# A change to a kernel

A Trainium2 kernel in Tile for eight cores. Each change is traced through the code before it is run; then its result is given, and at the end why.

## The inputs

From the reference program:

~~~python
D_MODEL = 2048
BATCH = 1
SEQ = 128
DEPTH = 2
DEC_BATCH = 1
DEC_SEQ = 512
PAST_LEN = 128
GRID_W = 64
N_DIR = 2
EPS = 1e-6
ROPE_BASE = 10000.0
GLA_HEADS = 6
GLA_DK = 64
GLA_DV = 128
GLA_WIDTH = GLA_HEADS * GLA_DV
GLA_QK_WIDTH = GLA_HEADS * GLA_DK
GLA_LORA = 16
GLA_CHUNK = 64
GLA_GATE_NORM = 16.0
GLA_LOG_DECAY_MIN = -1.0
CM_GROUPS = 4
CM_GROUP_DIM = 128
CM_WIDTH = CM_GROUPS * CM_GROUP_DIM
CM_CHUNK = 128
RW_HEADS = 12
RW_HEAD_DIM = 64
RW_WIDTH = RW_HEADS * RW_HEAD_DIM
RW_DECAY_LORA = 64
RW_ICLR_LORA = 64
RW_GN_EPS = 64e-5
MIX_WIDTH = GLA_WIDTH + CM_WIDTH + RW_WIDTH
SPLIT_SIZES = (GLA_QK_WIDTH, GLA_QK_WIDTH, GLA_WIDTH, GLA_WIDTH, GLA_LORA,
               CM_WIDTH, CM_WIDTH, CM_WIDTH,
               RW_WIDTH, RW_WIDTH, RW_WIDTH, RW_WIDTH, RW_DECAY_LORA, RW_ICLR_LORA)
IN_WIDTH = 7056
kernel_name = 'hybrid_gla_chunkmlp_rwkv7_dit_step'
_first_inputs = setup_float32
_narrow_inputs = setup_float32
~~~

The reference program's inputs, by name, type and shape, before any split over the cores:

~~~text
x_prompt: bfloat16 [1, 128, 2048]
x_sample: bfloat16 [1, 512, 2048]
state_gla: bfloat16 [1, 2, 2, 6, 64, 128]
state_rwkv: bfloat16 [1, 2, 2, 12, 64, 64]
c: bfloat16 [1, 2048]
c_ctx: bfloat16 [2048]
w_mod: bfloat16 [2, 2048, 6144]
b_mod: bfloat16 [2, 6144]
norm_w: bfloat16 [2, 2048]
w_in: bfloat16 [2, 2048, 7056]
w_out: bfloat16 [2, 2048, 2048]
gla_a2: bfloat16 [2, 2, 16, 384]
gla_a_bias: bfloat16 [2, 2, 384]
gla_norm_w: bfloat16 [2, 768]
cm_norm_w: bfloat16 [2, 512]
cm_ws: bfloat16 [2, 4, 128, 128]
cm_bs: bfloat16 [2, 4, 128]
rw_w0: bfloat16 [2, 2, 768]
rw_w2: bfloat16 [2, 2, 64, 768]
rw_a0: bfloat16 [2, 2, 768]
rw_a2: bfloat16 [2, 2, 64, 768]
rw_kk: bfloat16 [2, 768]
rw_ka: bfloat16 [2, 768]
rw_rk: bfloat16 [2, 12, 64]
rw_gn_w: bfloat16 [2, 768]
final_norm_w: bfloat16 [2048]
~~~

## The kernel

This version passes the check below. Parts that the changes do not touch are left out, as marked.

~~~python
import numpy as np
import ml_dtypes
from contextlib import ExitStack
from concourse import mybir
import concourse.bass as bass
ACT = mybir.ActivationFunctionType
ALU = mybir.AluOpType
BF = mybir.dt.bfloat16
F32 = mybir.dt.float32
I32 = mybir.dt.int32
NCORE = 8
T = 640
NT = 5
NCH = 10
C0 = float(np.exp(-0.5))
SEGS = ((0, 0, 128), (1, 128, 640))
HSEGS = (((0, 0, 128), (1, 128, 384)), ((1, 384, 640),))
HALF = ((0, 384), (384, 640))
TILES = (1, 2, 0, 3)
FW = (6, 7, 2, 3, 4, 5, 8, 9)
def input_shard_spec():
    return {}
def _consts():
# ... lines 24 to 50 left out
    mm = m % 64
# ... lines 52 to 60 left out
    row, col = t // 64, t % 64
# ... lines 62 to 78 left out
    return arr.astype(ml_dtypes.bfloat16), off
def kernel(tc, ins, outs):
    with ExitStack() as es:
        _build(es, tc, ins, outs)
def _build(es, tc, ins, outs):
    nc = tc.nc
    es.enter_context(nc.allow_low_precision(reason="bf16 data"))
    GR = [list(range(NCORE))]
# ... lines 87 to 90 left out
    big = es.enter_context(tc.sbuf_pool(name="bigs", bufs=1))
# ... lines 92 to 95 left out
    tp = es.enter_context(tc.sbuf_pool(name="tp", bufs=2))
# ... lines 97 to 100 left out
    def tab(vals):
        e = vals[0]
        slope = vals[1] - vals[0]
        if slope:
            e = e + slope * pid
        for j in range(1, 8):
            d = vals[j] - vals[j - 1] - slope
            if d:
                e = e + d * ((pid + (8 - j)) >> 3)
        return nc.s_assert_within(e, min(vals), max(vals), skip_runtime_bounds_check_because="a table over the 8 core indices") if not isinstance(e, int) else e
    def PB(w="R", dt=F32):
        return pb.tile([128, 1024 if dt == F32 else 2048], dt, name="pb" + w)
    def PS(dt=F32):
        return psm.tile([128, 512 if dt == F32 else 1024], dt, name="pst")
    def V(t, lo, n):
        return t[:, lo:lo + n]
    mm = nc.tensor.matmul
    arr, off = _consts()
    cdram = nc.inline_tensor(arr)
    CW = arr.shape[1]
    C = cst.tile([128, CW], BF, name="C")
    CE = off["cent"][0]
    nc.sync.dma_start(out=C[:, 0:CE], in_=cdram[:, 0:CE])
    def cc_(k, lo=0, n=None):
        o, w = off[k]
        return C[:, o + lo:o + (w if n is None else lo + n)]
    ident = cc_("ident")
# ... lines 128 to 135 left out
    MK = cst.tile([128, 4], F32, name="MK")
    R = list(range(8))
# ... lines 138 to 142 left out
    prm = cst.tile([128, 128], BF, name="prm")
    nc.vector.memset(prm[:], 0.0)
    ROW = {}
    rr = [0]
    def addrow(name, n, at=None):
        if at is not None:
            rr[0] = at
        ROW[name] = rr[0]
        rr[0] += n
        return ROW[name]
    def load_wmod(l, parts, r_=None):
        v = ins["w_mod"][l].rearrange("(kt p) n -> p kt n", p=128)
        r_ = {} if r_ is None else r_
        for s in parts:
            t = wm_p.tile([128, 16, 256], BF, name="wmod")
            nc.sync.dma_start(out=t[:], in_=v[:, :, bass.ds(256 * pid + 2048 * s, 256)])
            r_[s] = t
        return r_
    def two(v):
        return v.rearrange("r (a n) -> r a n", n=64)
    def pair_rows(v, r0, n):
        w = v.rearrange("r (g n) -> r g n", n=64)
        nc.sync.dma_start(out=prm[r0:r0 + n, :].rearrange("r (a n) -> r a n", a=2), in_=w[:, bass.ds(pid, 2, step=4), :])
    xin = st.tile([128, 2, T], BF, name="rh")[:].rearrange("p a b -> p (a b)").rearrange("p (t n) -> p t n", t=NT)
# ... lines 167 to 201 left out
    PR = cst.tile([128, 128], F32, name="PR")
    def after(ins, anchor):
        if anchor:
            tc.add_manual_dep(ins.ins, anchor[-1].ins.name,
                              mybir.DependencyInfo(mybir.DependencyClass.NoSync, mybir.DependencyReason.DATA),
                              reason="spread over the solve")
    def prm_t(lo, hi_, anchor=()):
        pp_ = PS(BF)
        after(nc.tensor.transpose(pp_[:, 0:hi_ - lo], prm[lo:hi_, :], ident[lo:hi_, lo:hi_]), anchor)
        nc.vector.tensor_copy(PR[:, lo:hi_], pp_[:, 0:hi_ - lo])
    prm_t(0, 32)
    def col(name, i=0):
        r = ROW[name] + i
        return PR[:, r:r + 1]
    t4 = [0, 0, 0, 0, 1, 1, 1, 1]
    oG = [0 if c < 6 else c - 5 for c in R]
    def offs(a, second):
        return tab([a + 64 * c for c in R]), tab(second)
    WSPEC = {
# ... lines 221 to 235 left out
    WORD = ["WA", "LO", "K", "R", "V", "QK", "GV", "RG", "GG"]
    def load_win(l, names, d=None, gate=None):
        v = ins["w_in"][l].rearrange("(kt p) n -> p kt n", p=128)
        d = {} if d is None else d
        for nm in names:
            t = wp.tile([128, 16, 16 if nm == "LO" else 128], BF, name="w" + nm)
# ... lines 242 to 250 left out
    def load_wout(l, gate=None):
        t = wp.tile([128, 8, 2, 256], BF, name="wout")
        v = ins["w_out"][l]
        if gate is not None:
            gate(t)
        cs = bass.ds(256 * pid, 256)
        nc.sync.dma_start(out=t[:, 0:6, 1, :], in_=v[0:768, cs].rearrange("(s p) n -> p s n", p=128))
        nc.sync.dma_start(out=t[:, 6:8, 1, :], in_=v[768:1024, cs].rearrange("(s p) n -> p s n", p=128))
        nc.sync.dma_start(out=t[0:64, :, 0, :], in_=v[1280:1792, cs].rearrange("(s p) n -> p s n", p=64))
        nc.sync.dma_start(out=t[64:128, 0:4, 0, :], in_=v[1024:1280, cs].rearrange("(s p) n -> p s n", p=64))
        nc.sync.dma_start(out=t[64:128, 4:8, 0, :], in_=v[1792:2048, cs].rearrange("(s p) n -> p s n", p=64))
        return t
    def load_small(l, eng):
        return load_small2(l, eng, load_small1(l, eng))
    def load_small1(l, eng):
        d = {}
        W2 = wp2.tile([128, 2, 128], BF, name="W2")
        A2 = wp2.tile([128, 2, 128], BF, name="A2")
# ... lines 269 to 276 left out
        GA2 = wp2.tile([128, 2, 64], BF, name="GA2")
# ... lines 278 to 282 left out
    def load_small2(l, eng, d):
        BSG = wp2.tile([128, 128], BF, name="BSG")
# ... lines 285 to 287 left out
        BSR = wp2.tile([128, 128], BF, name="BSR")
        eng.dma_start(out=BSR[:], in_=ins["cm_bs"][l, gR, :].to_broadcast([128, 128]))
        WS = t1p.tile([128, 2, 128], BF, name="WS")
        eng.dma_start(out=WS[:, 0, :], in_=ins["cm_ws"][l, gG, :, :].rearrange("a i j -> (a i) j"))
        eng.dma_start(out=WS[:, 1, :], in_=ins["cm_ws"][l, gR, :, :].rearrange("a i j -> (a i) j"))
        SI = t1p.tile([128, 2, 128], BF, name="SI")
# ... lines 294 to 297 left out
        SGI = wp2.tile([128, 128], BF, name="SGI")
# ... lines 299 to 303 left out
    def derive(l, d, anchor=()):
        derive1(l, d, anchor)
        derive2(l, d, anchor)
    def derive1(l, d, anchor=()):
        PC = wp2.tile([128, 16], F32, name="PC")
# ... lines 309 to 317 left out
        RKB = wp2.tile([128, 128], BF, name="RKB")
# ... lines 319 to 321 left out
    def derive2(l, d, anchor=()):
        WS, SI, BSG, BSR = d["WS"], d["SI"], d["BSG"], d["BSR"]
        p = PS(BF)
        WST = wp2.tile([128, 2, 128], BF, name="WST")
# ... lines 326 to 331 left out
        SIT = wp2.tile([128, 2, 128], BF, name="SIT")
# ... lines 333 to 336 left out
    xT = cst.tile([128, 2, T], F32, name="xT")
# ... lines 338 to 343 left out
    sc_t = cst.tile([128, 32], F32, name="sc_t")
    nc.scalar.activation(sc_t[:], PR[:, cr:cr + 32], ACT.Tanh, scale=0.5)
    nc.vector.tensor_scalar(sc_t[:], sc_t[:], 0.5, 0.5, ALU.mult, ALU.add)
    SC = cst.tile([128, 2, 16], BF, name="SC")
    nc.vector.tensor_tensor(SC[:].rearrange("p a k -> p (a k)"), sc_t[:], PR[:, cr:cr + 32], ALU.mult)
    MOD = [cst.tile([128, 6, 2], F32, name=f"mod{l}") for l in range(2)]
    def modulation(l, wmod, parts, alloc=lambda: PB("G")):
        M = MOD[l]
# ... lines 352 to 365 left out
    def rsqrt_small(ps, n, scale, eps, op=ALU.add):
        xs = tp.tile([128, 10], F32, name="rs_x")
        it = tp.tile([128, 10], I32, name="rs_i")
        y = tp.tile([128, 10], F32, name="rs_y")
        tt = tp.tile([128, 10], F32, name="rs_t")
# ... lines 371 to 379 left out
    def rsqrt_act(ps, n, scale, eps_ap):
        xs = tp.tile([128, 10], F32, name="rq_x")
        y = tp.tile([128, 10], F32, name="rq_y")
        nc.scalar.activation(xs[:, 0:n], ps, ACT.Sqrt, scale=scale, bias=eps_ap)
        nc.vector.reciprocal(y[:, 0:n], xs[:, 0:n])
        return y
    def stats(pieces, nh, rhs_n, which=None):
        p = PB(which) if which else PS()
        for t in range(NT):
            for i, (sq, rhs) in enumerate(pieces):
                mm(p[:, t * nh:(t + 1) * nh], lhsT=sq[:, t * 128:(t + 1) * 128], rhs=rhs,
                   start=i == 0, stop=i == len(pieces) - 1)
        return p[:, 0:NT * nh]
    def bcast(y, nh, which="R"):
        w = 128 // nh
        yb_ = tp.tile([128, 10], BF, name="ybf")
        nc.vector.tensor_copy(yb_[:, 0:NT * nh], y[:, 0:NT * nh])
        p = PB(which)
        for t in range(NT):
            for h in range(nh):
                mm(p[h * w:(h + 1) * w, t * 128:(t + 1) * 128], lhsT=yb_[:, t * nh + h:t * nh + h + 1].to_broadcast([128, w]),
                   rhs=ident, start=True, stop=True)
        return p[:, 0:T]
    def gather(dst, src, pat, tag):
        with tc.collective(replica_groups=GR, shared_outs=[dst], sems=1) as cc:
            (recv,) = cc.sems
            inc = cc.remote_dma_broadcast_einops(dst, src, remote_sem=recv, repeat=pat)
            cc.wait_inc(recv, inc, acquire=[dst])
    def rms(tag):
        sq = [sb("xsq0"), sb("xsq1")]
        for a, b in HALF:
            for j in range(2):
                nc.scalar.activation(sq[j][:, a:b], xT[:, j, a:b], ACT.Square)
        p = stats([(sq[0], cc_("ones", 0, 1)), (sq[1], cc_("ones", 0, 1))], 1, 1)
        mine = tp.tile([128, NT], F32, name="ssm")
        every = tp.tile([128, 8, NT], F32, name="sse")
        nc.vector.tensor_copy(mine[:], p)
        gather(every[:], mine[:], "R p j -> S p R j", tag)
        if tag == "r0":
            dum = tp.tile([128, 1], F32, name="dum")
            nc.scalar.activation(dum[:], sq[1][:, T - 1:T], ACT.Sqrt)
        return every
    def rms_b(every, gate=None):
        tot = tp.tile([128, NT], F32, name="sst")
        nc.vector.tensor_reduce(tot[:], every[:].rearrange("p r j -> p j r"), mybir.AxisListType.X, ALU.add)
        if gate is not None:
            gate(tot)
        y = rsqrt_act(tot[:], NT, 1.0 / 2048.0, EPS[:, 0:1])
        return bcast(y, 1)
    MT = cst.tile([128, 2, NCH, 128], BF, name="MT")
    nc.gpsimd.memset(MT[:], 0.0)
    SSB = cst.tile([128, 2, NCH, 128], BF, name="SSB")
    nc.gpsimd.memset(SSB[:, 1], 0.0)
    ZB = cst.tile([128, 128], BF, name="ZB")
    nc.gpsimd.memset(ZB[:], 0.0)
    SH = cst.tile([128, 2, 80], BF, name="SH")
    nc.gpsimd.memset(SH[:], 0.0)
    nc.gpsimd.memset(SH[64:65, 0, :], 1.0)
    nc.gpsimd.memset(SH[0:32, 1, :], 1.0)
    EPS = cst.tile([128, 2], F32, name="EPS")
    nc.gpsimd.memset(EPS[:, 0:1], 1e-6)
    nc.gpsimd.memset(EPS[:, 1:2], 64e-5)
    lnq = cst.tile([128, 1], F32, name="lnq")
    nc.gpsimd.memset(lnq[:], float(np.log(0.125)))
    hlast = []
    def make_h(l, M, bc, gate2=None):
        hT = big.tile([128, 8, 2, T], BF, name="xch")
        h = st.tile([128, 2, T], BF, name="OM")
        for j in range(2):
            tmp = sb("htmp", dt=F32) if j == 0 else sk("NG", (128, NCH, 128))[:].rearrange("p c n -> p (c n)").bitcast(F32)
            nc.vector.tensor_tensor(tmp[:], xT[:, j, :], bc, ALU.mult)
            for cd, a, b in SEGS:
                if j == 0:
                    nc.scalar.activation(h[:, j, a:b], tmp[:, a:b], ACT.Identity, scale=M[:, 2 + j, cd:cd + 1],
                                         bias=M[:, j, cd:cd + 1])
                else:
                    hlast.append(nc.vector.tensor_scalar(h[:, j, a:b], tmp[:, a:b], M[:, 2 + j, cd:cd + 1],
                                                         M[:, j, cd:cd + 1], ALU.mult, ALU.add))
        dum = tp.tile([128, 1], F32, name="dum")
        nc.scalar.activation(dum[:], h[:, 0, T - 1:T], ACT.Tanh)
        with tc.collective(replica_groups=GR, shared_outs=[hT[:]], sems=2) as cc:
            for j in range(2):
                cc.remote_dma_broadcast_einops(hT[:, :, j, :], h[:, j, :], remote_sem=cc.sems[j], repeat="R p f -> S p R f")
            for j in range(2):
                cc.wait_inc(cc.sems[j], 16, acquire=[hT[:, :, j, :]])
        if gate2 is not None:
            gate2(h)
        return hT, h
    KTO = list(range(0, 16, 2)) + list(range(1, 16, 2))
    def gproj(hT, w, n, which, step=4, anchor=()):
        p = PB(which)
        for i, kt in enumerate(KTO):
            for a, b in ((0, 512), (512, T)):
                m_ = mm(p[0:n, a:b], lhsT=w[:, kt, 0:n], rhs=hT[:, kt // 2, kt % 2, a:b], start=i == 0, stop=i == 15)
                if i % step == 0 and a == 0:
                    after(m_, anchor)
            if i % step == step - 1:
                yield
        return p[0:n, 0:T]
    def shp(t, shape):
        if len(shape) == 2:
            return t[:]
        if len(shape) == 3:
            return t[:].rearrange("p (a b) -> p a b", a=shape[1])
        return t[:].rearrange("p (a b c) -> p a b c", a=shape[1], b=shape[2])
    def sb(name, shape=(128, T), dt=BF):
        if dt == F32:
            return shp(rf.tile([128, T], F32, name="rf"), shape)
        return shp(roR.tile([128, T], BF, name="roR"), shape)
    def sg(name, shape=(128, T)):
        return shp(roG.tile([128, T], BF, name="roG"), shape)
    def sk(name, shape=(128, T), dt=BF):
        return st.tile(list(shape), dt, name=name)
    def acp(out, in_):
        nc.scalar.activation(out, in_, ACT.Copy)
    def vcp(out, in_):
        nc.vector.tensor_copy(out, in_)
    ps_ = [slice(0, 64), slice(64, 128)]
    tri = [cc_("tri", 256 * d, 256) for d in range(2)]
    def silu_gate(p, tg, g, o):
        nc.scalar.activation(tg, p, ACT.Tanh, scale=0.5)
        nc.scalar.activation(g, p, ACT.Copy, scale=0.5)
        nc.vector.scalar_tensor_tensor(o, tg, 1.0, g, ALU.add, ALU.mult)
    def cm(vT, sqs, wst, bs, nw, rows, vcols, vt, out, u):
        y = rsqrt_small(stats(sqs, 1, 1, "G"), NT, 1.0 / 128.0, 1e-6)
        yield
        p = PB("G", BF)
        for t in range(NT):
            nc.tensor.transpose(p[:, t * 128:(t + 1) * 128], vT[:, t * 128:(t + 1) * 128], ident)
        nc.vector.tensor_tensor(vt, p[:, 0:T].rearrange("p (t n) -> p t n", n=128),
                                y[:, 0:NT].unsqueeze(2).to_broadcast([128, NT, 128]), ALU.mult)
        yield
        p = PB("G")
        for t in range(NT):
            mm(p[rows, t * 128:(t + 1) * 128], lhsT=vt[:, t, vcols], rhs=wst, start=True, stop=True)
        nc.vector.scalar_tensor_tensor(out[rows, :].rearrange("p (t n) -> p t n", n=128),
                                       p[rows, 0:T].rearrange("p (t n) -> p t n", n=128), nw[rows, :],
                                       bs[rows, :].unsqueeze(1).to_broadcast([bs[rows, :].shape[0], NT, 128]),
                                       ALU.mult, ALU.add)
        nc.vector.tensor_tensor(out[rows, :], out[rows, :], u[rows, :], ALU.mult)
        yield
    hi = slice(64, 128)
    def layer(l, hT, h_own, W, S, M, wm, wm_next, mid=None, pre=None, gate=None):
        PC = S.get("PC")
        OMT = sk("OM", (128, 2, T))
        OM = [OMT[:, 0, :], OMT[:, 1, :]]
        SM = sk("SM", (128, 256))
        k, r, v, kkn, bon, rg = sk("k"), sk("r"), sk("v"), sk("kkn"), sk("bon"), sk("rg")
        ALS = sk("ALS", (128, 2, T))
        box = {}
        def run(g):
            while True:
                try:
                    next(g)
                except StopIteration as e:
                    return e.value
        def glgen():
            p = yield from gproj(hT, W["QK"], 128, "G")
            yield
            qk = sk("qk")
            acp(qk[:], p)
            p = PB("G")
            for t in range(NT):
# ... lines 543 to 545 left out
            ez = sg("ez")
            nc.scalar.activation(ez[:], p[:, 0:T], ACT.Exp, scale=-1.0)
            nc.scalar.activation(ez[:], ez[:], ACT.Ln, bias=1.0)
            la = sg("la", (128, NT, 128))
            nc.vector.tensor_scalar(la.rearrange("p t n -> p (t n)"), ez[:], -1.0 / 16.0, -1.0, ALU.mult, ALU.max)
            yield
            p = yield from gproj(hT, W["GV"], 128, "G")
            yield
            gv = sk("gv")
            acp(gv[:], p)
            VG = sg("VG", (128, NT, 128))
            p = PB("G")
# ... lines 558 to 562 left out
            eb, enb = sg("eb"), sg("enb")
            eg = sk("eg", (128, NCH), F32)
            pv = p[:, 0:T].rearrange("p (c i) -> p c i", i=64)
            for d in range(2):
# ... lines 567 to 608 left out
            KTT = sg("KTT", (128, NT, 128))
# ... lines 610 to 614 left out
            NG = sk("NG", (128, NCH, 128))
# ... lines 616 to 628 left out
            SG = sk("SG", (128, NCH, 128))
            for d in range(2):
                for first, n in ((0, 2), (2, 8)):
# ... lines 632 to 636 left out
                    else:
                        nc.gpsimd.tensor_copy(SG[ps_[d], order[0], :], S["SGI"][ps_[d], :])
                    for i, c in enumerate(order):
                        if i + 1 < n:
                            dst = SG[ps_[d], order[i + 1], :]
                        elif first == 0:
                            dst = SM[ps_[d], 128:256]
                        else:
                            continue
                        nc.vector.scalar_tensor_tensor(dst, SG[ps_[d], c, :], eg[ps_[d], c:c + 1], NG[ps_[d], c, :],
                                                       ALU.mult, ALU.add)
                    yield
            og, osq = sg("og"), sg("osq")
# ... lines 650 to 659 left out
            pv = p[:].rearrange("p (q x) -> p q x", q=2)[:, :, 0:320].rearrange("p q (t n) -> p t q n", n=64)
            vcp(og.rearrange("p (t q n) -> p t q n", q=2, n=64), pv)
            nc.scalar.activation(osq.rearrange("p (t q n) -> p t q n", q=2, n=64), pv, ACT.Square)
            yield
            y = rsqrt_small(stats([(osq, cc_("ones", 0, 1))], 1, 1, "G"), NT, 1.0 / 128.0, 1e-6)
            on = sg("on")
            nc.vector.scalar_tensor_tensor(on[:], og[:], PC[:, 6:7], bcast(y, 1, "G"), ALU.mult, ALU.mult)
# ... lines 667 to 669 left out
            yield
            cmg = sg("cmo")
            yield from cm(qk, [(sqv, cc_("ones", 0, 1))], S["WST"][:, 0, :], S["BSG"], PC[:, 7:8], slice(0, 128),
                          slice(0, 128), sg("cmvt", (128, NT, 128)), cmg, gv)
            nc.vector.tensor_tensor(on[:], on[:], cmg[:], ALU.add)
            while not box.get("GG"):
                next(rgn, None)
                yield
            nc.vector.tensor_tensor(OM[1], on[:], gg[:], ALU.mult)
            OT = big.tile([128, 8, 2, T], BF, name="xch")
            box["OT"] = OT
            gather(OT[:, :, 1, :], OM[1], "R p f -> S p R f", f"og{l}")
            yield
            sq1, sq2 = sg("cms1"), sg("cms2")
            nc.vector.tensor_tensor(sq1[hi, :], k[hi, :], k[hi, :], ALU.mult)
            nc.vector.tensor_tensor(sq2[hi, :], v[hi, :], v[hi, :], ALU.mult)
            yield
            cmo = sg("cmo2")
            yield from cm(k, [(sq1[hi, :], cc_("ones", 0, 1)[hi, :]), (sq2[hi, :], cc_("ones", 0, 1)[hi, :])],
                          S["WST"][:, 1, :], S["BSR"], PC[:, 5:6], hi, hi, sg("cmvt", (128, NT, 128)), cmo, r)
            box["cmo"] = cmo
            yield
            if wm_next is not None:
                modulation(l + 1, wm_next, (1,))
                yield
                derive(l + 1, late["S1"], anchor)
        gg = sk("gg")
        anchor = []
        def rgen():
            for nm, o in (("GG", gg), ("RG", rg)):
                p = yield from gproj(hT, W[nm], 128, "R", 2, anchor)
                yield
                silu_gate(p, sb("sgt"), sb("sgg"), o[:])
                box[nm] = True
                if nm == "GG":
                    nc.gpsimd.tensor_tensor(ks[:], ks[:], kd1[:], ALU.add)
                    nc.gpsimd.tensor_tensor(ks[:], r[:], ks[:], ALU.mult)
                else:
# ... lines 708 to 714 left out
        def fill(n=1):
            for _ in range(n):
                try:
                    next(gen)
                except StopIteration:
                    return False
            return True
# ... lines 722 to 734 left out
            def wa(j):
                for kt in range(j, 16, 2):
                    mm(pw[:, 0:80], lhsT=W["WA"][:, kt, :], rhs=hs8[:, kt // 2, kt % 2, :], start=kt == 0, stop=kt == 15)
# ... lines 738 to 762 left out
        if pre is not None:
            pre()
            PC = S["PC"]
        def wide(big_=False):
            if big_:
                p = PB()
                return [(p, 0, T)]
            return [(PS(), 0, 384), (PS(), 384, T)]
        def tmm(w, fn):
            for p, a, b in w:
                for t in range(a // 128, b // 128):
                    fn(p[:, t * 128 - a:t * 128 - a + 128], t)
        def w2(d, big_=False):
            w = wide(big_)
            tmm(w, lambda o, t: mm(o, lhsT=ALS[0:65, 0, t * 128:(t + 1) * 128], rhs=S["W2"][0:65, d, :], start=True, stop=True))
            tw = sb("tw", dt=F32)
            lw = sb("lw", (128, NT, 128))
            lwf = lw.rearrange("p t n -> p (t n)")
            for p, a, b in w:
                nc.scalar.activation(tw[:, a:b], p[:, 0:b - a], ACT.Tanh, scale=0.5)
            nc.vector.tensor_scalar(lwf, tw[:], -0.5 * C0, -0.5 * C0, ALU.mult, ALU.add)
            return lw
        def a2(d, big_=False):
            w = wide(big_)
            ti, kf = sb("ti"), sb("kf")
            for p, a, b in w:
                for c, e in ((a, min(b, 512)), (512, b)) if b - a > 512 else ((a, b),):
                    mm(p[:, c - a:e - a], lhsT=S["A2"][64:128, d, :], rhs=ALS[64:128, 1, c:e], start=True, stop=True)
            for p, a, b in w:
                nc.scalar.activation(ti[:, a:b], p[:, 0:b - a], ACT.Tanh, scale=0.5, bias=PC[:, 2 + d:3 + d])
            nc.vector.tensor_scalar(kf[:], ti[:], PC[:, 0:1], PC[:, 1:2], ALU.mult, ALU.add)
            nc.vector.tensor_scalar(ti[:], ti[:], -0.5, -0.5, ALU.mult, ALU.add)
            nc.vector.tensor_tensor(kf[:], k[:], kf[:], ALU.mult)
            return ti, kf
        AR, BT, KT, EE = [], [], [], []
        ARA = sk("ar", (128, 2, 2, T))
        def cumi(d, lw, big_=False):
            w = wide(big_)
            tmm(w, lambda o, t: mm(o, lhsT=lw[:, t, :], rhs=tri[d][:, 0:128], start=True, stop=True))
            eL, eN = sb("eL"), sb("eN")
            ee = sk(f"ee{d}", (128, NCH), F32)
            e0 = 63 if d == 0 else 0
            for p, a, b in w:
                nc.scalar.activation(eN[:, a:b], p[:, 0:b - a], ACT.Exp, scale=-1.0)
                nc.scalar.activation(eL[:, a:b], p[:, 0:b - a], ACT.Exp)
                nc.scalar.activation(ee[:, a // 64:b // 64], p[:, 0:b - a].rearrange("p (c i) -> p c i", i=64)[:, :, e0], ACT.Exp)
            EE.append(ee)
            return eL, eN
        def cume(d, lw, big_=False):
            w = wide(big_)
            tmm(w, lambda o, t: mm(o, lhsT=lw[:, t, :], rhs=tri[d][:, 128:256], start=True, stop=True))
            eP = sb("eP")
            for p, a, b in w:
                nc.scalar.activation(eP[:, a:b], p[:, 0:b - a], ACT.Exp)
            return eP
        def prod(d, ti, kd, eL, eN, eP):
            nc.vector.tensor_tensor(ti[:], kkn[:], ti[:], ALU.mult)
            nc.vector.tensor_tensor(ti[:], ti[:], eN[:], ALU.mult)
            ar = ARA[:, d]
            nc.vector.tensor_tensor(ar[:, 0, :], kkn[:], eP[:], ALU.mult)
            kt_ = sb("kt")
            nc.vector.tensor_tensor(kt_[:], kd[:], eN[:], ALU.mult)
            nc.vector.tensor_tensor(ar[:, 1, :], r[:], eL[:], ALU.mult)
            AR.append(ar); BT.append(ti); KT.append(kt_)
        vcp(r[:], pr)
        vbox = []
        def vgen():
            p = yield from gproj(hT, W["V"], 128, "G", 2)
            vbox.append(p)
        vg = vgen()
        def pv(n_):
            for _ in range(n_):
                next(vg, None)
        with tc.manual_schedule(engines={mybir.EngineType.PE}):
# ... lines 837 to 856 left out
            VT = sk("VT", (128, NT, 128))
# ... lines 858 to 862 left out
        IK = [(ti0, kd0), (ti1, kd1)]
        ks = IK[0][1]
        kd1 = IK[1][1]
        MA = [sk(f"ma{t}", (128, 2, 2, 320)) for t in range(NT)]
        X = [sk(f"x{t}", (128, 4, 128)) for t in range(NT)]
        TOK = [sk(f"tok{t}", (128, 2, 2, 128)) for t in range(NT)]
        TTs = [sk(f"tt{t}", (128, 4, 64)) for t in range(NT)]
        QNs = [sk(f"qn{t}", (128, 4, 2, 64)) for t in range(NT)]
        rh = sk("rh", (128, 2, T))
# ... lines 872 to 897 left out
        def stV(t):
            p = PS()
            for d in range(2):
                for h in range(2):
                    u = d * 2 + h
                    for q in range(2):
                        mm(p[ps_[q], u * 64:(u + 1) * 64], lhsT=MA[t][ps_[q], d, h, 128:192],
                           rhs=VT[ps_[q], t, h * 64:(h + 1) * 64], start=True, stop=True)
            acp(X[t][:, :, 64:128], p[:, 0:256].rearrange("p (u n) -> p u n", u=4))
        def stR(t, i):
            if i == 1:
                mav = MA[t][:].rearrange("p d h n -> p (d h) n")
                Q = [[mav[ps_[q], u, 256:320] for u in range(4)] for q in range(2)]
                QT = [[mav[ps_[q], u, 0:64] for u in range(4)] for q in range(2)]
            else:
                Q = [[QNs[t][ps_[q], u, 0, :] for u in range(4)] for q in range(2)]
                QT = [[QNs[t][ps_[q], u, 1, :] for u in range(4)] for q in range(2)]
# ... lines 915 to 935 left out
        def stX(t):
            p = PS()
            for u in range(4):
                for q in range(2):
                    mm(p[ps_[q], u * 128:(u + 1) * 128], lhsT=TTs[t][ps_[q], u, :], rhs=X[t][ps_[q], u, :], start=True, stop=True)
            acp(X[t][:].rearrange("p u n -> p (u n)"), p[:, 0:512])
# ... lines 942 to 960 left out
        SS = sk("SS", (128, 2, NCH, 64))
        SF = sk("SF", (128, 2, 64))
        def ss_init():
            for d in range(2):
                nc.gpsimd.memset(SS[:, d, d, :], 0.0)
                for h in range(2):
                    nc.gpsimd.tensor_copy(SS[ps_[h], d, 9 if d else 6, :], S["SIT"][ps_[h], d, h * 64:(h + 1) * 64])
        yp = []
        def yp0():
            for wh, w in (("R", 192), ("G", 128)):
                ypt = PB(wh)
                yp.append([ypt[:, 0:512], ypt[:, 512:1024]])
                for q in range(2):
                    mm(yp[-1][q][:, 0:w], lhsT=ZB[:], rhs=cc_("cos", 0, w), start=True, stop=False)
        def yps(t, q):
            e = t // 3
            return yp[e][q][:, (t - 3 * e) * 64:(t - 3 * e) * 64 + 64]
        def intra(t):
            for d in range(2):
                for a in range(2):
                    for h in range(2):
                        for q in range(2):
                            ph = yps(t, q)[ps_[h], :]
                            if a == 0:
                                mm(ph, lhsT=X[t][ps_[q], 2 * d + h, 64:128], rhs=MA[t][ps_[q], d, h, 64:128],
                                   start=False, stop=False)
                            else:
                                mm(ph, lhsT=VT[ps_[q], t, h * 64:(h + 1) * 64], rhs=MA[t][ps_[q], d, h, 192:256],
                                   start=False, stop=False)
        def inter(c):
            cs = slice(c * 64, c * 64 + 64)
            for d in range(2):
                if c == d:
                    continue
                w_ = S["SIT"][:, d, :] if c == (9 if d else 6) else SSB[:, d, c, :]
                mm(yps(c // 2, c % 2), lhsT=w_, rhs=rh[:, d, cs], start=False, stop=d == 1 and c in (2, 5, 6, 9))
        def spre(sp):
            pp_ = [PS(), PS()]
            for p in pp_:
                mm(p[:, 0:64], lhsT=ZB[:], rhs=ZB[:, 0:64], start=True, stop=False)
            for a in range(2):
                for h in range(2):
                    for p, (d, c, _) in zip(pp_, sp):
                        t, q = c // 2, c % 2
                        mm(p[ps_[h], 0:64], lhsT=TOK[t][ps_[q], d, a, h * 64:(h + 1) * 64],
                           rhs=VT[ps_[q], t, h * 64:(h + 1) * 64] if a else X[t][ps_[q], 2 * d + h, 64:128],
                           start=False, stop=False)
            return pp_
        def smt(p, d, c, dst):
            mm(p[:, 0:64], lhsT=MT[:, d, c, :], rhs=SS[:, d, c, :], start=False, stop=True)
            if dst is None:
# ... lines 1012 to 1018 left out
            elif d == 0:
                nc.gpsimd.tensor_tensor(SSB[:, d, dst, :].rearrange("p (a n) -> p a n", a=2),
                                        SS[:, d, dst, :].unsqueeze(1).to_broadcast([128, 2, 64]),
                                        cc_("bo").rearrange("p (a n) -> p a n", a=2), ALU.mult)
            else:
                for h in range(2):
                    acp(SSB[ps_[h], d, dst, h * 64:(h + 1) * 64], SS[ps_[h], d, dst, :])
        def lat(i):
            return [(0, FW[i], FW[i + 1]), (1, FW[7 - i], FW[6 - i])]
# ... lines 1028 to 1032 left out
        def scan_steps(a, b):
            for i in range(a, b):
                while len(pres) < min(len(steps), i + 1):
                    pres.append(spre(steps[len(pres)]))
                for (d, c, dst), p in zip(steps[i], pres[i]):
                    smt(p, d, c, dst)
                if i + 1 < min(len(steps), b):
                    pres.append(spre(steps[i + 1]))
                work[i]()
# ... lines 1042 to 1054 left out
                run(rgn)
                ss_init()
                yp0()
                scan_steps(0, 2)
        while fill(1):
            pass
        nc.gpsimd.tensor_tensor(bon[hi, :], bon[hi, :], box["cmo"][hi, :], ALU.add)
        nc.gpsimd.tensor_tensor(bon[:], bon[:], rg[:], ALU.mult)
        scan_steps(2, len(steps))
        dum = tp.tile([128, 1], F32, name="dum")
        nc.scalar.activation(dum[:], SS[:, 1, 8, 0:1], ACT.Square)
        nc.scalar.activation(dum[:], dum[:], ACT.Sqrt)
        yb, ysq, yn = sb("yb"), sb("ysq"), sb("yn")
        OT = box["OT"]
        for e, (a, b) in enumerate(HALF):
            for q in range(2):
                (acp if q else vcp)(yb[:, a:b].rearrange("p (t q n) -> p t q n", q=2, n=64)[:, :, q, :],
                                    yp[e][q][:, 0:(b - a) // 2].rearrange("p (t n) -> p t n", n=64))
            pc = PS()
            mm(pc[:, 0:b - a], lhsT=cc_("cent"), rhs=yb[:, a:b], start=True, stop=True)
            nc.scalar.activation(ysq[:, a:b], pc[:, 0:b - a], ACT.Square)
            nc.vector.scalar_tensor_tensor(yn[:, a:b], pc[:, 0:b - a], PC[:, 4:5], rg[:, a:b], ALU.mult, ALU.mult)
            nt = (b - a) // 128
            p = PS()
            for t in range(nt):
                mm(p[:, 2 * t:2 * t + 2], lhsT=ysq[:, a + t * 128:a + t * 128 + 128], rhs=cc_("ones2"), start=True, stop=True)
            y = rsqrt_act(p[:, 0:2 * nt], 2 * nt, 1.0 / 64.0, EPS[:, 1:2])
            yb_ = tp.tile([128, 10], BF, name="ybf")
            nc.vector.tensor_copy(yb_[:, 0:2 * nt], y[:, 0:2 * nt])
            p = PS()
            for t in range(nt):
                for h in range(2):
                    mm(p[ps_[h], t * 128:(t + 1) * 128], lhsT=yb_[:, t * 2 + h:t * 2 + h + 1].to_broadcast([128, 64]),
                       rhs=ident, start=True, stop=True)
            nc.vector.tensor_tensor(yn[:, a:b], p[:, 0:b - a], yn[:, a:b], ALU.mult)
            nc.vector.tensor_tensor(OM[0][:, a:b], yn[:, a:b], bon[:, a:b], ALU.add)
        with tc.collective(replica_groups=GR, shared_outs=[OT[:, :, 0, :]], sems=2) as cc:
            for e, (a, b) in enumerate(HALF):
                cc.remote_dma_broadcast_einops(OT[:, :, 0, a:b], OM[0][:, a:b], remote_sem=cc.sems[e], repeat="R p f -> S p R f")
            for e, (a, b) in enumerate(HALF):
                cc.wait_inc(cc.sems[e], 16, acquire=[OT[:, :, 0, a:b]])
        pf = [PS(), PS()]
        for h in range(2):
            for d in range(2):
                mm(pf[h][ps_[h], d * 64:(d + 1) * 64], lhsT=SF[ps_[h], d, :], rhs=ident[ps_[h], h * 64:(h + 1) * 64],
                   start=True, stop=True)
        for h in range(2):
            acp(SM[ps_[h], 0:128], pf[h][ps_[h], 0:128])
        SA = sk("ar", (128, 2, 2, T))[:].rearrange("p a b c -> p (a b c)")[:, 0:2048].rearrange("p (r n) -> p r n", r=8)
        gather(SA, SM[:], "R p n -> S p R n", f"s{l}")
        for d in range(2):
            nc.sync.dma_start(out=outs[3][0, l, d, 0:8].rearrange("h v k -> v h k"), in_=SA[0:64, :, d * 64:(d + 1) * 64])
            nc.sync.dma_start(out=outs[3][0, l, d, 8:12].rearrange("h v k -> v h k"), in_=SA[64:128, 4:8, d * 64:(d + 1) * 64])
            nc.sync.dma_start(out=outs[2][0, l, d].rearrange("h k v -> k h v"), in_=SA[ps_[d], 0:6, 128:256])
        po = []
        for wh in "RG":
            p = PB(wh)
            po.append([p[:, 0:512], p[:, 512:1024]])
        def oproj(sl, e):
            a, b = HALF[e]
            for j in range(2):
                for kt in range(8):
                    m_ = mm(po[e][j][:, 0:b - a], lhsT=wout[:, kt, sl, j * 128:(j + 1) * 128], rhs=OT[:, kt, sl, a:b],
                            start=sl == 1 and kt == 0, stop=sl == 0 and kt == 7)
                    if kt == 0 and sl == 1:
                        after(m_, anchor)
        oproj(1, 0)
        oproj(1, 1)
        for e in range(2):
            oproj(0, e)
            for j in range(2):
                for cd, a, b in HSEGS[e]:
                    o = a - HALF[e][0]
                    nc.vector.scalar_tensor_tensor(xT[:, j, a:b], po[e][j][:, o:o + b - a], M[:, 4 + j, cd:cd + 1],
                                                   xT[:, j, a:b], ALU.mult, ALU.add)
    win0, wmod1, late = {}, {}, {}
    S0 = {}
    every = rms("r0")
    prm_t(32, 64)
    modulation(0, wmod0, (0, 1), PS)
    def gate2(h):
        def gate(t):
            if len(t.shape) == 2:
                vcp(t[0:1, CE:CE + 1], h[0:1, 1, T - 1:T])
            elif t.shape[2] > 16:
                vcp(t[0:1, 0, 0:128:64], h[0:1, 1, T - 2:T])
            else:
                vcp(t[0:1, 0, 0:1], h[0:1, 1, T - 1:T])
        for nm in ("WA", "LO", "R"):
            load_win(0, [nm], win0, gate)
        S0.update(load_small1(0, nc.sync))
    def gate4(t):
        e = t.shape[2]
        def gate(w):
            if len(w.shape) == 2:
                vcp(w[0:1, CE:CE + 1], t[0:1, 1, e - 1:e])
            else:
                vcp(w[0:1, 0, 0:128:64], t[0:1, 1, e - 2:e])
        load_win(0, ["V"], win0, gate)
        load_small2(0, nc.sync, S0)
        gate(C)
        nc.sync.dma_start(out=C[:, CE:CW], in_=cdram[:, CE:CW])
        for nm in WORD[5:]:
            load_win(0, [nm], win0, gate)
        late["wout0"] = load_wout(0)
        load_wmod(0, (2,), wmod0)
        load_wmod(1, (0,), wmod1)
        late["S1"] = load_small(1, nc.sync)
        load_wmod(1, (1,), wmod1)
        late["win1"] = {}
        load_win(1, ["WA"], late["win1"], gate)
        load_win(1, ["LO"], late["win1"], lambda w: vcp(w[0:1, 0, 0:1], t[0:1, 1, e - 1:e]))
        load_win(1, WORD[2:], late["win1"])
        load_wmod(1, (2,), wmod1)
    def gateK(t):
        load_win(0, ["K"], win0, lambda w: vcp(w[0:1, 0, 0:128:64], t[0:1, 0:2]))
        nc.sync.dma_start(out=MK[:], in_=mkd[bass.ds(pid, 1), :, :].rearrange("a p c -> (a p) c"))
        late_params()
    hT0, h0 = make_h(0, MOD[0], rms_b(every, gateK), gate2)
    layer(0, hT0, h0, win0, S0, MOD[0], wmod0, wmod1, lambda: prm_t(64, 128), lambda: derive1(0, S0), gate4)
    def gate3(h):
        late["wout1"] = load_wout(1, lambda t: vcp(t[:, :, :, 0], h[:, 1, T - 16:T].rearrange("p (a b) -> p a b", a=8)))
    hT1, h1 = make_h(1, MOD[1], rms_b(rms("r1")), gate3)
    layer(1, hT1, h1, late["win1"], late["S1"], MOD[1], wmod1, None)
    bc = rms_b(rms("f"))
    yT = sk("OM", (128, 2, T))
    for j in range(2):
        nc.vector.scalar_tensor_tensor(yT[:, j, :], xT[:, j, :], col("final", j), bc, ALU.mult, ALU.mult)
    yt = sk("rh", (128, 2, T))[:].rearrange("p a b -> p (a b)").rearrange("p (t n) -> p t n", t=NT)
    for j in range(2):
        p = PS(BF)
        for t in range(NT):
            nc.tensor.transpose(p[:, t * 128:(t + 1) * 128], yT[:, j, t * 128:(t + 1) * 128], ident)
        nc.any.tensor_copy(yt[:, :, j * 128:(j + 1) * 128], p[:, 0:T].rearrange("p (t n) -> p t n", n=128))
    YA = big.tile([128, 8, NT, 256], BF, name="xch")
    gather(YA[:], yt, "R p t n -> S p R t n", "y")
    nc.sync.dma_start(out=outs[0][0].rearrange("p (s n) -> p s n", s=8), in_=YA[:, :, 0, :])
    for t in range(4):
        nc.sync.dma_start(out=outs[1][0, TILES[t] * 128:(TILES[t] + 1) * 128, :].rearrange("p (s n) -> p s n", s=8), in_=YA[:, :, t + 1, :])
~~~

## The check

Each version is built for the chip and then run in the instruction-level simulator with its race detector on. The run must end, and the outputs must be finite and agree with the reference within bounds. A version can fail by a data race, a semaphore race, a deadlock, NaN or inf, wrong values, a read of memory that it has not written, or a refusal by the build. The simulator fills memory that was never written with NaN and refuses most reads of bytes that still belong to an earlier tile. Tile gives a tile its slot at its first write; tiles of one tag take their slots in the order in which the code first writes them, while other ready work may be reordered; a deadlock over slots is found when the kernel is built. The race detector takes semaphore waits and drains, with what follows from them, as order. Queue order serves between TensorE's matmuls and transposes, except in the row-tile case below; on another engine it does not order a compute instruction's write after an earlier compute instruction's read, whatever the distance. It also counts as data races, when nothing orders them, two engines on one PSUM bank and 32-partition quadrant, reads included; two matmuls from different row tiles of one tiling mode into one bank and quadrant; and two Pool instructions in which different Q7 cores both read or both write the same 16 partitions, the cores being counted from each operand's start partition. A wait on an engine's compute instruction covers its earlier compute instructions. Most reads of SBUF or PSUM bytes last written under another tensor's name are refused, padding included.

## Change 1, to the kernel above

~~~diff
--- before.py
+++ after.py
@@ -442,8 +442,9 @@
     lnq = cst.tile([128, 1], F32, name="lnq")
     nc.gpsimd.memset(lnq[:], float(np.log(0.125)))
     hlast = []
+    XW = 8 * NT * 258
     def make_h(l, M, bc, gate2=None):
-        hT = big.tile([128, 8, 2, T], BF, name="xch")
+        hT = big.tile([128, XW], BF, name="xch")[:, 0:16 * T].rearrange("p (r a f) -> p r a f", r=8, a=2)
         h = st.tile([128, 2, T], BF, name="OM")
         for j in range(2):
             tmp = sb("htmp", dt=F32) if j == 0 else sk("NG", (128, NCH, 128))[:].rearrange("p c n -> p (c n)").bitcast(F32)
@@ -457,7 +458,7 @@
                                                          M[:, j, cd:cd + 1], ALU.mult, ALU.add))
         dum = tp.tile([128, 1], F32, name="dum")
         nc.scalar.activation(dum[:], h[:, 0, T - 1:T], ACT.Tanh)
-        with tc.collective(replica_groups=GR, shared_outs=[hT[:]], sems=2) as cc:
+        with tc.collective(replica_groups=GR, shared_outs=[hT], sems=2) as cc:
             for j in range(2):
                 cc.remote_dma_broadcast_einops(hT[:, :, j, :], h[:, j, :], remote_sem=cc.sems[j], repeat="R p f -> S p R f")
             for j in range(2):
@@ -519,7 +520,7 @@
         nc.vector.tensor_tensor(out[rows, :], out[rows, :], u[rows, :], ALU.mult)
         yield
     hi = slice(64, 128)
-    def layer(l, hT, h_own, W, S, M, wm, wm_next, mid=None, pre=None, gate=None):
+    def layer(l, hT, h_own, W, S, M, wm, wm_next, mid=None, pre=None, gate=None, post=None):
         PC = S.get("PC")
         OMT = sk("OM", (128, 2, T))
         OM = [OMT[:, 0, :], OMT[:, 1, :]]
@@ -676,7 +677,7 @@
                 next(rgn, None)
                 yield
             nc.vector.tensor_tensor(OM[1], on[:], gg[:], ALU.mult)
-            OT = big.tile([128, 8, 2, T], BF, name="xch")
+            OT = big.tile([128, XW], BF, name="xch")[:, 0:16 * T].rearrange("p (r a f) -> p r a f", r=8, a=2)
             box["OT"] = OT
             gather(OT[:, :, 1, :], OM[1], "R p f -> S p R f", f"og{l}")
             yield
@@ -1061,6 +1062,19 @@
         nc.gpsimd.tensor_tensor(bon[hi, :], bon[hi, :], box["cmo"][hi, :], ALU.add)
         nc.gpsimd.tensor_tensor(bon[:], bon[:], rg[:], ALU.mult)
         scan_steps(2, len(steps))
+        pf = [PS(), PS()]
+        for h in range(2):
+            for d in range(2):
+                mm(pf[h][ps_[h], d * 64:(d + 1) * 64], lhsT=SF[ps_[h], d, :], rhs=ident[ps_[h], h * 64:(h + 1) * 64],
+                   start=True, stop=True)
+        for h in range(2):
+            acp(SM[ps_[h], 0:128], pf[h][ps_[h], 0:128])
+        SA = sk("ar", (128, 2, 2, T))[:].rearrange("p a b c -> p (a b c)")[:, 0:2048].rearrange("p (r n) -> p r n", r=8)
+        gather(SA, SM[:], "R p n -> S p R n", f"s{l}")
+        for d in range(2):
+            nc.sync.dma_start(out=outs[3][0, l, d, 0:8].rearrange("h v k -> v h k"), in_=SA[0:64, :, d * 64:(d + 1) * 64])
+            nc.sync.dma_start(out=outs[3][0, l, d, 8:12].rearrange("h v k -> v h k"), in_=SA[64:128, 4:8, d * 64:(d + 1) * 64])
+            nc.sync.dma_start(out=outs[2][0, l, d].rearrange("h k v -> k h v"), in_=SA[ps_[d], 0:6, 128:256])
         dum = tp.tile([128, 1], F32, name="dum")
         nc.scalar.activation(dum[:], SS[:, 1, 8, 0:1], ACT.Square)
         nc.scalar.activation(dum[:], dum[:], ACT.Sqrt)
@@ -1093,19 +1107,6 @@
                 cc.remote_dma_broadcast_einops(OT[:, :, 0, a:b], OM[0][:, a:b], remote_sem=cc.sems[e], repeat="R p f -> S p R f")
             for e, (a, b) in enumerate(HALF):
                 cc.wait_inc(cc.sems[e], 16, acquire=[OT[:, :, 0, a:b]])
-        pf = [PS(), PS()]
-        for h in range(2):
-            for d in range(2):
-                mm(pf[h][ps_[h], d * 64:(d + 1) * 64], lhsT=SF[ps_[h], d, :], rhs=ident[ps_[h], h * 64:(h + 1) * 64],
-                   start=True, stop=True)
-        for h in range(2):
-            acp(SM[ps_[h], 0:128], pf[h][ps_[h], 0:128])
-        SA = sk("ar", (128, 2, 2, T))[:].rearrange("p a b c -> p (a b c)")[:, 0:2048].rearrange("p (r n) -> p r n", r=8)
-        gather(SA, SM[:], "R p n -> S p R n", f"s{l}")
-        for d in range(2):
-            nc.sync.dma_start(out=outs[3][0, l, d, 0:8].rearrange("h v k -> v h k"), in_=SA[0:64, :, d * 64:(d + 1) * 64])
-            nc.sync.dma_start(out=outs[3][0, l, d, 8:12].rearrange("h v k -> v h k"), in_=SA[64:128, 4:8, d * 64:(d + 1) * 64])
-            nc.sync.dma_start(out=outs[2][0, l, d].rearrange("h k v -> k h v"), in_=SA[ps_[d], 0:6, 128:256])
         po = []
         for wh in "RG":
             p = PB(wh)
@@ -1127,6 +1128,8 @@
                     o = a - HALF[e][0]
                     nc.vector.scalar_tensor_tensor(xT[:, j, a:b], po[e][j][:, o:o + b - a], M[:, 4 + j, cd:cd + 1],
                                                    xT[:, j, a:b], ALU.mult, ALU.add)
+            if post is not None:
+                post(e)
     win0, wmod1, late = {}, {}, {}
     S0 = {}
     every = rms("r0")
@@ -1175,19 +1178,49 @@
     def gate3(h):
         late["wout1"] = load_wout(1, lambda t: vcp(t[:, :, :, 0], h[:, 1, T - 16:T].rearrange("p (a b) -> p a b", a=8)))
     hT1, h1 = make_h(1, MOD[1], rms_b(rms("r1")), gate3)
-    layer(1, hT1, h1, late["win1"], late["S1"], MOD[1], wmod1, None)
-    bc = rms_b(rms("f"))
-    yT = sk("OM", (128, 2, T))
-    for j in range(2):
-        nc.vector.scalar_tensor_tensor(yT[:, j, :], xT[:, j, :], col("final", j), bc, ALU.mult, ALU.mult)
-    yt = sk("rh", (128, 2, T))[:].rearrange("p a b -> p (a b)").rearrange("p (t n) -> p t n", t=NT)
-    for j in range(2):
-        p = PS(BF)
-        for t in range(NT):
-            nc.tensor.transpose(p[:, t * 128:(t + 1) * 128], yT[:, j, t * 128:(t + 1) * 128], ident)
-        nc.any.tensor_copy(yt[:, :, j * 128:(j + 1) * 128], p[:, 0:T].rearrange("p (t n) -> p t n", n=128))
-    YA = big.tile([128, 8, NT, 256], BF, name="xch")
-    gather(YA[:], yt, "R p t n -> S p R t n", "y")
-    nc.sync.dma_start(out=outs[0][0].rearrange("p (s n) -> p s n", s=8), in_=YA[:, :, 0, :])
-    for t in range(4):
-        nc.sync.dma_start(out=outs[1][0, TILES[t] * 128:(TILES[t] + 1) * 128, :].rearrange("p (s n) -> p s n", s=8), in_=YA[:, :, t + 1, :])
+    NW = 258
+    fin = {}
+    def post(e):
+        a, b = HALF[e]
+        t0, t1 = a // 128, b // 128
+        nt = t1 - t0
+        if e == 0:
+            fin["yT"] = sk("OM", (128, 2, T))
+            fin["sq"] = [sb("xsq0"), sb("xsq1")]
+            fin["yt"] = sk("ar", (128, 2, 2, T))[:].rearrange("p a b c -> p (a b c)")[:, 0:NT * NW].rearrange("p (t n) -> p t n", n=NW)
+        yT, sq, yt = fin["yT"], fin["sq"], fin["yt"]
+        p, ps = PS(BF), PS()
+        for j in range(2):
+            nc.vector.tensor_scalar(yT[:, j, a:b], xT[:, j, a:b], col("final", j), None, ALU.mult)
+            nc.scalar.activation(sq[j][:, a:b], xT[:, j, a:b], ACT.Square)
+            for t in range(t0, t1):
+                o = (j * nt + t - t0) * 128
+                nc.tensor.transpose(p[:, o:o + 128], yT[:, j, t * 128:(t + 1) * 128], ident)
+        for t in range(t0, t1):
+            for j in range(2):
+                mm(ps[:, t - t0:t - t0 + 1], lhsT=sq[j][:, t * 128:(t + 1) * 128], rhs=cc_("ones", 0, 1), start=j == 0, stop=j == 1)
+        for j in range(2):
+            (vcp if j else acp)(yt[:, t0:t1, j * 128:(j + 1) * 128],
+                                p[:, j * nt * 128:(j + 1) * nt * 128].rearrange("p (t n) -> p t n", n=128))
+        vcp(yt[:, t0:t1, 256:258].bitcast(F32), ps[:, 0:nt].unsqueeze(2))
+    layer(1, hT1, h1, late["win1"], late["S1"], MOD[1], wmod1, None, post=post)
+    yt = fin["yt"]
+    YA = big.tile([128, XW], BF, name="xch")[:].rearrange("p (r t n) -> p r t n", r=8, n=NW)
+    TH = [(a // 128, b // 128) for a, b in HALF]
+    with tc.collective(replica_groups=GR, shared_outs=[YA], sems=2) as cc:
+        for e, (a, b) in enumerate(TH):
+            cc.remote_dma_broadcast_einops(YA[:, :, a:b, :], yt[:, a:b, :], remote_sem=cc.sems[e], repeat="R p t n -> S p R t n")
+        for e, (a, b) in enumerate(TH):
+            cc.wait_inc(cc.sems[e], 16, acquire=[YA[:, :, a:b, :]])
+    for e, (a, b) in enumerate(TH):
+        n = b - a
+        tot = tp.tile([128, NT], F32, name="sst")
+        nc.vector.tensor_reduce(tot[:, 0:n], YA[:, :, a:b, 256:258].bitcast(F32).rearrange("p r t o -> p (t o) r"),
+                                mybir.AxisListType.X, ALU.add)
+        y = rsqrt_act(tot[:, 0:n], n, 1.0 / 2048.0, EPS[:, 0:1])
+        for t in range(a, b):
+            v_ = YA[:, :, t, 0:256]
+            nc.vector.tensor_scalar(v_[:, 0:5], v_[:, 0:5], y[:, t - a:t - a + 1], None, ALU.mult)
+            nc.scalar.activation(v_[:, 5:8], v_[:, 5:8], ACT.Copy, scale=y[:, t - a:t - a + 1])
+            dst = outs[0][0] if t == 0 else outs[1][0, TILES[t - 1] * 128:(TILES[t - 1] + 1) * 128, :]
+            nc.sync.dma_start(out=dst.rearrange("p (s n) -> p s n", s=8), in_=v_)
~~~

### Trace

1. Hunks in order.
- `XW = 8 * NT * 258` = 10320; `hT` becomes a view of a flat [128, 10320] tile of tag `xch`.
- `shared_outs=[hT]` replaces `[hT[:]]`.
- `layer` gains `post`.
- `OT` becomes the same kind of view of tag `xch`.
- The state block (`pf`, `SM`, `SA`, its gather, six DMAs) moves from after the OT exchange to just after `scan_steps(2, len(steps))`; it uses two `pst` tiles, tag `ar`, one semaphore.
- `post(e)` runs inside the final loop of `layer`.
- The tail is replaced: `post` uses tags `OM`, `roR`, `ar` and two `pst` banks per half; `YA` is `xch` with rows of 258, one collective with two semaphores, then scaling in place and five output DMAs.

2. Tag `xch`. The old tile holds 8·2·640 = 10240 elements; the new one 10320, which is 160 bytes more per partition. The view `[:, 0:16 * T]` takes 10240 and splits into r=8, a=2, f=640, with strides 1280, 640, 1 as before. Could the 80 spare elements be read in hT or OT? `hT[:, kt // 2, kt % 2, a:b]` and `OT[:, kt, sl, a:b]` end at element 10239. In YA the split 8·5·258 uses all 10320, so every element needs a writer there; step 7 takes that up. Space: 160 bytes is small, and the total cannot be formed from the printed lines.

3. State block moved up. Who writes `SM` before the gather reads it? `SM[ps_[d], 128:256]` is written in `glgen`, and `while fill(1)` has exhausted the generator by then. `SM[ps_[h], 0:128]` comes from the two `acp` calls. `SF` is written by `smt` in the branch `dst is None`, whose lines are left out; every `smt` call is issued by `scan_steps(2, len(steps))`, which still precedes the block. `SA` takes the single `ar` slot from `ARA`, whose `AR` users belong to the stages before `scan_steps(2, len(steps))`. The release of `ARA` waits for all its accessors, so nothing depends on the removed position after the exchange.

4. Could the new order hang? On every core the sequence is og gather, s gather, OT half 0 exchange. The program is the same on all eight cores, so no core waits for s while a peer waits first for OT half 0. `OT[:, :, 0, :]` needs no SA data, and SA needs release of `ar` plus peers' `SM`. `pf` takes two `pst` tiles while `yp` holds the `pbR` and `pbG` tiles; `spre` already keeps pairs of `pst` alive, and those are consumed by `smt` before `pf` must be filled. No cycle appears.

5. `post(0)`, slots. `sk("OM")` follows `OMT`; its last readers are the sends of OM[0] and OM[1], and `oproj` reads OT only. `sk("ar")` follows SA, read last by six DMAs that do not depend on `post`. The two `roR` tiles follow `yb`, `ysq`, `yn`; `post(1)` accesses them too, so they live across both halves. `yt` needs 5·258 = 1290 of 2560 elements. Does `post(0)` run ahead of its data? It reads `xT[:, j, 0:384]`, whose update is traced just above as HSEGS[0] = 0–128 and 128–384; half 1 covers 384–640.

6. `post`, PSUM. Half 0: nt = 3, offsets (j·3+t)·128 = 0 to 640, ending at 768 of 1024 bf16, one bank. Half 1: nt = 2, t = 3, 4, offsets 0 to 384. `ps`: column 0 gets j=0 with start, then j=1; column 1 starts next, which clears the bank's bits but leaves column 0's finished data. The Trainium skill's PSUM page says `first_mm` clears bits, not data, over the bank, and each group here is closed before the next opens. `acp` (j=0) and `vcp` (j=1) both read the one bank `p` from ScalarE and VectorE: is that a bank conflict? Both reads are of the same tile, and same-bank accesses of one tile by two engines are serialised when dependencies are traced. The `og`/`osq` pair in the code has this shape too, and the serialisation is what orders it.

7. Bytes of `yt`. Columns 0–127 are written by `acp`, 128–255 by `vcp`, 256–257 by `vcp(yt[:, t0:t1, 256:258].bitcast(F32), ps[:, 0:nt].unsqueeze(2))`. Byte start is 516t + 512: 512, 1028, 1544, 2060, 2576, all multiples of 4; the stride 258 halves to 129 words. All 1290 elements are written before the sends, so YA is full: half 0 sends t 0–2, half 1 t 3–4, from eight ranks.

8. Could the fp32 sum, carried as two bf16 elements, become NaN? The upper half of a finite fp32 has a finite exponent, but the lower half can have bits 14–7 all ones, about one in 256, and there are 5120 such sums. Any of those reads as NaN or inf if looked at as bf16. The instructions that touch columns 256–257 are the copy, which writes F32, the remote DMA, which has equal dtypes at both ends, and the reduce, which reads F32. `v_` stops at column 256, so no arithmetic sees the pattern as bf16. A finiteness test on bf16 DMA payload is the remaining doubt; nothing printed shows one.

9. Collective for YA. Two broadcasts with semaphores 0 and 1, each waited with 16, one increment stream per semaphore, the form of the OT exchange with its 384 and 256 splits. `"R p t n -> S p R t n"` fits src [128, 3, 258] and dst [128, 8, 3, 258], then 2 for half 1. YA's slot waits for the last `oproj` reads of OT, and `shared_outs=[YA]` covers the peers' side.

10. Final loop. Half 0: n = 3, the reduce input is [128, 3, 8] F32 with steps 129 and 1290·8/8/2 = 645 words; the output `tot[:, 0:3]` is read only to n. Is `(t o)` a legal merge? o has size 1, so the merged dim is t with step 129; it describes a regular pattern. `rq_y` and `sst` come from `tp` with two buffers, one per half. `y[:, t - a]` runs 0, 1, 2 then 0, 1. VectorE scales ranks 0–4, ScalarE 5–7, disjoint bytes; each is exactly in place. The output DMA reads `v_` after both through tracked dependencies. ACT Copy with a [128, 1] scale: the Trainium skill's ScalarE page describes scale as an immediate or a per-partition pointer.

11. Values. Old: x·final·rstd, then transpose. New: bf16(x·final) transposed, so tokens lie on partitions, matching `ps[:, t]` whose lhsT columns are tokens of tile t. The sum over ranks of 256 features each makes 2048, scale 1/2048, eps EPS column 0. One bf16 rounding, of x·final, is added, and that of rstd in `bcast` is dropped. Destinations: t=0 to outs[0], t≥1 to `TILES[t - 1]`, the former `TILES[t]` with `t + 1`.

12. Weighing: no ordering, slot or index fault was found. The riskiest new access is the fp32 sum inside bf16 rows; `YA[:, :, a:b, 256:258].bitcast(F32)` reads it only as F32, at word-aligned offsets, after its own half has been waited for. Residual doubt lies in view handling of the strided bitcast and in payload checks. The forecast is that the version passes.

Verdict before the run: it passes the check (chance of passing: 73 in 100).

### Result

The version produced NaN or inf.

~~~text
concourse.bass_interp.WorkerFailure: Worker process crashed during simulation: 1 (exit code 1), 3 (exit code 1), 4 (exit code 1), 5 (exit code 1), 7 (exit code 1), 8 (exit code 1)
Worker 1 raised bass_rust.NonfiniteError: ar_5353 has 1 nan elements, 0.0010093669250645996%
(The other workers' errors are in this exception's `raised`, and on stderr.)
~~~

## Trying a fix

Step 8 found this. The percentage gives 99072 elements, 128·3·258: worker 1's half 0 payload `yt` in `ar_5353`, checked as bf16. The bitcast sum supplies the NaN. The columns must hold real bf16 numbers: rounded sum and remainder, added in F32 by receivers.

~~~diff
--- before.py
+++ after.py
@@ -1203,5 +1203,7 @@
             (vcp if j else acp)(yt[:, t0:t1, j * 128:(j + 1) * 128],
                                 p[:, j * nt * 128:(j + 1) * nt * 128].rearrange("p (t n) -> p t n", n=128))
-        vcp(yt[:, t0:t1, 256:258].bitcast(F32), ps[:, 0:nt].unsqueeze(2))
+        vcp(yt[:, t0:t1, 256:257], ps[:, 0:nt].unsqueeze(2))
+        nc.vector.scalar_tensor_tensor(yt[:, t0:t1, 257:258], yt[:, t0:t1, 256:257], -1.0, ps[:, 0:nt].unsqueeze(2),
+                                       ALU.mult, ALU.add)
     layer(1, hT1, h1, late["win1"], late["S1"], MOD[1], wmod1, None, post=post)
     yt = fin["yt"]
@@ -1216,5 +1218,7 @@
         n = b - a
         tot = tp.tile([128, NT], F32, name="sst")
-        nc.vector.tensor_reduce(tot[:, 0:n], YA[:, :, a:b, 256:258].bitcast(F32).rearrange("p r t o -> p (t o) r"),
+        sse = tp.tile([128, 8, NT], F32, name="sse")
+        nc.vector.tensor_tensor(sse[:, :, 0:n], YA[:, :, a:b, 256], YA[:, :, a:b, 257], ALU.add)
+        nc.vector.tensor_reduce(tot[:, 0:n], sse[:, :, 0:n].rearrange("p r j -> p j r"),
                                 mybir.AxisListType.X, ALU.add)
         y = rsqrt_act(tot[:, 0:n], n, 1.0 / 2048.0, EPS[:, 0:1])
~~~

Both columns now hold finite bf16 values, so the payload holds no reinterpreted bits. The pair keeps about 16 bits of each sum, ample for the root. Tag `sse` already exists with two buffers and this shape, so no space is added; row width 258 stays. The remaining risk is a fault in the tail that the stop hid, such as the in-place scaling or output DMAs; it weighs little. Chance of passing: 85 in 100.

The patched version passed the check.

The pass confirms that the two bitcast columns were what the check refused; the patched version was not run on a chip. The patch puts real bf16 numbers where the refused pattern was and keeps the change whole: one exchange still carries values and sums. It gives up the low bits of each fp32 sum and adds one VectorE instruction per half on each side. The printed code shows no second place to mend.

## Why change 1 failed

The rule comes from the message: this transfer's source is tested for non-finite values in its operand's dtype. Before the change the sums went from `ssm` to `sse`, both F32, so no access named half a word as a bf16 number.

On a chip only the checker objects: sender and receiver are both bf16, a plain copy carries the bits, and the sole arithmetic reader takes them as F32 (not run).

The trace in hindsight. Step 8 had the mechanism and its rate, 5120 sums at 1 in 256, about 20 in all, yet weighed them wrongly and closed on "A finiteness test on bf16 DMA payload is the remaining doubt; nothing printed shows one." The printed check lists "NaN or inf" as a way to fail without limiting it to outputs or to arithmetic, and the broadcast's operand `yt[:, a:b, :]` is a BF view that includes columns 256 and 257. With some 20 expected patterns the failure was close to certain once such a test exists, so step 12 should not have left it as residual doubt.

Step 4 reasoned as if each collective held its core until its count came. `cc.wait_inc` by default executes nothing; later accesses to the `acquire` buffers wait. Its finding of no hang was not the point of failure. Step 3 says that every `smt` call is issued by `scan_steps(2, len(steps))`; the calls of the first two steps come from the earlier `scan_steps(0, 2)`, which also precedes the block, so its conclusion stands. Step 10's 645-word rank stride and step 7's alignment recount correctly.

To carry over. When fp32 words are packed into a bf16 tile by a bitcast, check every later access, transfers included, for the dtype under which it names those bytes: in this check a bf16 transfer is refused when half of such a word reads as a non-finite bf16 number.
